# A change to a kernel

A Trainium2 kernel in Tile. Each change is traced through the code before it is run; then its result is given, and at the end why.

## The inputs

From the reference program:

~~~python
D_MODEL = 1024
BATCH = 1
SEQ = 2048
DEPTH = 1
CTX_LEN = 256
GRID_W = 64
D_MIX = D_MODEL
D_CONV = D_MIX // 4
CONV_K = 31
D_SSM = D_MIX // 2
SSM_HEAD_DIM = 64
SSM_HEADS = D_SSM // SSM_HEAD_DIM
SSM_GROUPS = 2
SSM_STATE = 128
SSM_CONV_K = 4
SSM_CHUNK = 64
D_XBC = D_SSM + 2 * SSM_GROUPS * SSM_STATE
D_POOL = D_MIX - D_CONV - D_SSM
POOL_WINDOWS = (2, 4, 8, 16)
POOL_GROUP = D_POOL // len(POOL_WINDOWS)
D_FF = 2816
FFN_K = 3
IN_SPLITS = (D_CONV, 2 * D_CONV, 2 * D_CONV + D_SSM, 2 * D_CONV + D_SSM + D_XBC, 2 * D_CONV + D_SSM + D_XBC + 2 * SSM_HEADS)
IN_COLS = IN_SPLITS[-1] + D_POOL
N_MOD = 6
DEEPNORM_ALPHA = (2.0 * DEPTH) ** 0.25
DEEPNORM_BETA = (8.0 * DEPTH) ** -0.25
LN_EPS = 1e-5
RMS_EPS = 1e-5
DT_MIN = 1e-3
DT_MAX = 1e-1
kernel_name = 'hybrid_conv_ssd_pool_dit_block'
F32 = jnp.float32
~~~

The reference program's inputs, by name, type and shape:

~~~text
x: float32 [1, 2048, 1024]
c: float32 [1, 1024]
ctx: float32 [1, 256, 1024]
c_ctx: float32 [1024]
w_mod: float32 [1, 1024, 6144]
b_mod: float32 [1, 6144]
w_in: float32 [1, 1024, 2320]
conv_dw_w: float32 [1, 31, 256]
conv_dw_b: float32 [1, 256]
conv_ln_g: float32 [1, 256]
conv_ln_b: float32 [1, 256]
conv_pw_w: float32 [1, 256, 256]
conv_pw_b: float32 [1, 256]
ssm_conv_w: float32 [1, 2, 4, 1024]
ssm_conv_b: float32 [1, 2, 1024]
ssm_dt_bias: float32 [1, 2, 8]
ssm_A_log: float32 [1, 2, 8]
ssm_D: float32 [1, 2, 8]
ssm_norm_g: float32 [1, 512]
pool_w: float32 [1, 4, 64, 64]
pool_scale: float32 [1, 256]
w_out: float32 [1, 1024, 1024]
ln1_g: float32 [1, 1024]
ln1_b: float32 [1, 1024]
w_up: float32 [1, 1024, 5632]
ffn_dw_w: float32 [1, 3, 3, 2816]
ffn_dw_b: float32 [1, 2816]
w_down: float32 [1, 2816, 1024]
ln2_g: float32 [1, 1024]
ln2_b: float32 [1, 1024]
~~~

## The kernel

This version passes the check below. Parts that the changes do not touch are left out, as marked.

~~~python
from contextlib import ExitStack
import concourse.bass as bass
import concourse.tile as tile
from concourse import mybir
from concourse.masks import make_identity
F32 = mybir.dt.float32
F32R = mybir.dt.float32r
AL = mybir.AluOpType
AF = mybir.ActivationFunctionType
PSUM = bass.MemoryType.PSUM
P = 128
SEQ = 2048
# ... lines 13 to 15 left out
DSSM = 512
DFF = 2816
NF = DFF // P
CH = 512
NCH = SEQ // CH
NSUB = CH // P
HEADS = 8
TAPS = 31
# ... lines 24 to 26 left out
GW = 64
SB = 2
CUT = 704
YB = 3
LAG = TAPS // 2
COLS = [
    ("dw_w", 2 * TAPS), ("dw_b", 2), ("ln_g", 2), ("ln_b", 2), ("pw_b", 2),
    ("sc_w", 2 * 8 * 4), ("sc_b", 2 * 8), ("p_scale", 2), ("p_inv", 2),
# ... lines 35 to 42 left out
class Kern:
    def __init__(self, tc, t, scratch):
        self.tc, self.nc, self.t, self.s = tc, tc.nc, t, scratch
    def run(self):
        tc, t = self.tc, self.t
        with ExitStack() as es:
            self.cp = es.enter_context(tc.tile_pool(name="cp", bufs=1))
# ... lines 50 to 75 stand in the diff
            self.p3 = e3.enter_context(tc.tile_pool(name="p3", bufs=2, reuse_waits="tile"))
            for _ in self.mix(NCH - 1, cat):
                pass
            self.ffn_pre()
            hs = self.ffn_h2(NCH - 1)
            for c in reversed(range(1, NCH)):
# ... lines 82 to 88 stand in the diff
            e2.close()
            e1.close()
            self.pd = es.enter_context(tc.tile_pool(name="pd", bufs=1, side="right", reuse_waits="tile"))
            wd = []
            for f, _ in enumerate(self.ffn_up(0, hs)):
                if f % 2:
                    wd.append(self.down_w(0, f // 2))
            e3.close()
            eb.close()
            self.dn = es.enter_context(tc.tile_pool(name="dn", bufs=8, space=PSUM, reuse_waits="tile"))
# ... lines 99 to 104 stand in the diff
    def bank(self, pool, name):
        return pool.tile([P, 512], F32, tag="b", name=name)
    def col(self, n, i):
        return self.cols[:, COFF[n] + i : COFF[n] + i + 1]
    def split(self, src, hi, lo):
        nc = self.nc
        nc.scalar.activation(hi, src, AF.Copy)
        nc.gpsimd.tensor_tensor(lo, src, hi.bitcast(F32), AL.subtract)
    def load_w(self, src, name):
        w = self.wp.tile([P, 1024], F32, tag="wraw", name=f"wr_{name}")
        hi = self.wp.tile([P, 1024], F32R, tag="whi", name=f"wh_{name}", bufs=3)
        lo = self.wp.tile([P, 1024], F32R, tag="wlo", name=f"wl_{name}", bufs=3)
        self.nc.sync.dma_start(w.rearrange("p (k t) -> p k t", k=2) if len(src.shape) == 3 else w, src)
        self.split(w, hi, lo)
        return hi, lo
    def mm3(self, out, a, b, first, last):
        nc = self.nc
        nc.tensor.matmul(out, a[0], b[0], start=first, stop=False)
        nc.tensor.matmul(out, a[0], b[1], start=False, stop=False)
        nc.tensor.matmul(out, a[1], b[0], start=False, stop=last)
    def rstd(self, out, var, pool, n, name, scale=1.0, eps=LN_EPS, np_=P):
        nc = self.nc
        v = pool.tile([P, n], F32, tag=f"rv{n}", name=f"rv_{name}")[:np_]
        nc.vector.tensor_scalar(v, var, scale, eps, AL.mult, AL.add)
# ... lines 129 to 133 left out
        nc.vector.tensor_scalar(q, q, -0.5, 1.5, AL.mult, AL.add)
# ... lines 135 to 148 left out
    def ssd_consts(self):
# ... lines 150 to 164 left out
        nc.vector.tensor_scalar(self.Arow, self.Arow, -1.0, 0.0, AL.mult, AL.add)
        self.acol = {}
        self.state = [None, None]
    def mod_first(self):
# ... lines 169 to 173 left out
        with tc.tile_pool(name="pm", bufs=2) as pm:
            for q in range(2):
                js = slice(4 * q, 4 * q + 4)
                bank = self.bank(self.mm, f"mod{q}")
                acc = [pm.tile([P, 512], F32, tag=f"ma{m}", name=f"ma{q}_{m}", bufs=1) for m in range(2)]
                for k in range(KD):
                    w = pm.tile([P, 1024], F32, tag="wm", name=f"wm{q}_{k}", bufs=8)
                    nc.sync.dma_start(w, t["w_mod"][q, k])
                    nc.tensor.matmul(bank[0:2, :], self.scol[:, k, :], w[:, 512:1024], start=(k == 0), stop=(k == KD - 1))
                    for m in range(2):
                        sk = self.scol[:, k, m : m + 1]
                        if k == 0:
                            nc.vector.tensor_scalar(acc[m], w[:, 0:512], sk, 0.0, AL.mult, AL.add)
                        else:
                            nc.vector.scalar_tensor_tensor(acc[m], w[:, 0:512], sk, acc[m], AL.mult, AL.add)
                row = pm.tile([2, 512], F32, tag="mrow", name=f"mrow{q}")
                nc.scalar.activation(row, bank[0:2, :], AF.Copy)
                tp = self.bank(self.si, f"modT{q}")
                for j in range(4):
                    nc.tensor.transpose(tp[:, 2 * j : 2 * j + 2], row[:, j * P : (j + 1) * P], self.ident[0:2, 0:2])
                    for m in range(2):
                        o = 8 + 4 * j + 2 * m
                        nc.tensor.matmul(tp[:, o : o + 2], acc[m][:, j * P : (j + 1) * P], self.ones[:, 0:2], start=True, stop=True)
                bq = [bm[:, g, js].unsqueeze(2).to_broadcast([P, 4, 2]) for g in range(2)]
                nc.vector.tensor_tensor(mc[:, 0, js, :], tp[:, 8:24].rearrange("p (j m b) -> p j m b", m=2, b=2)[:, :, :, 0], bq[0], AL.add)
                nc.vector.scalar_tensor_tensor(mc[:, 1, js, :], tp[:, 0:8].rearrange("p (j m) -> p j m", m=2), 1.0, bq[1], AL.add, AL.add)
# ... lines 200 to 208 stand in the diff
                nc.vector.tensor_scalar(acc, w, sk, 0.0, AL.mult, AL.add)
            else:
                nc.vector.scalar_tensor_tensor(tot if k == KD - 1 else acc, w, sk, acc, AL.mult, AL.add)
        ps = self.bank(self.lo, f"modp{q}")
        for j in range(4):
            nc.tensor.matmul(ps[:, 2 * j : 2 * j + 2], tot[:, j * P : (j + 1) * P], self.ones[:, 0:2], start=True, stop=True)
        nc.vector.tensor_tensor(
            self.modc2[:, 4 * q : 4 * q + 4], ps[:, 0:8].rearrange("p (j m) -> p j m", m=2)[:, :, 0],
            self.cols[:, COFF["bmod"] + 16 + 4 * q : COFF["bmod"] + 20 + 4 * q], AL.add)
    def mod_finish(self):
        nc = self.nc
        s1 = self.modc2[:, 16:24]
        nc.vector.tensor_scalar(s1, s1, 1.0, 1.0, AL.mult, AL.add)
        g1 = self.cols[:, COFF["ln1_g"] : COFF["ln1_g"] + 8]
        b1 = self.cols[:, COFF["ln1_b"] : COFF["ln1_b"] + 8]
        nc.vector.tensor_tensor(self.h2s, s1, g1, AL.mult)
        nc.vector.tensor_tensor(self.h2b, s1, b1, AL.mult)
        nc.vector.tensor_tensor(self.h2b, self.h2b, self.modc2[:, 8:16], AL.add)
        self.g1a = self.cp.tile([P, 8], F32, name="g1a")
        nc.vector.tensor_scalar(self.g1a, self.modc2[:, 0:8], 1.0 / ALPHA, 0.0, AL.mult, AL.add)
        for r, o in ((1, 24),):
            tp = self.bank(self.mm, f"grT{r}")
            nc.tensor.transpose(tp[0:8, 0:P], self.modc2[:, o : o + 8], self.ident)
            gr = self.p1.tile([8, P], F32, tag="grow", name=f"grow{r}", bufs=1)
            nc.vector.tensor_copy(gr, tp[0:8, 0:P])
            nc.sync.dma_start(self.s[f"g{r + 1}"][0].rearrange("(a b) -> a b", b=P), gr)
    def make_h(self, src, n, m, name):
        nc, p1 = self.nc, self.p1
        hs = []
        for k in range(KD):
            x = self.pc.tile([P, 512], F32, tag="xr", name=f"x_{name}_{k}", bufs=3)
            nc.sync.dma_start(x[:, :n], src(k))
            hi = self.ph.tile([P, 512], F32R, tag="hhi", name=f"hhi_{name}_{k}", bufs=8)
            lo = self.ph.tile([P, 512], F32R, tag="hlo", name=f"hlo_{name}_{k}", bufs=8)
            nc.scalar.activation(x[:, :n], x[:, :n], AF.Identity, bias=self.modc[:, k, m : m + 1], scale=self.modc[:, 8 + k, m : m + 1])
            self.split(x[:, :n], hi[:, :n], lo[:, :n])
            hs.append((hi, lo))
        return hs
    def proj(self, w, hs, n, name, order=tuple(range(KD))):
        ps = self.bank(self.mm, f"ps_{name}")
# ... lines 249 to 252 left out
    def conv4(self, out, raw, lo, n, d, j, name):
        nc = self.nc
        acc = self.pc.tile([P, 515], F32, tag="cacc", name=f"ca_{name}", bufs=3)
# ... lines 256 to 264 left out
    def dt_path(self, hs, n, key, name):
        nc, sp = self.nc, self.sp
        ns = n // P
        ps = self.bank(self.mm, f"dt_{name}")
# ... lines 269 to 277 left out
            return (self.p1 if tag[2] == "_" else sp).tile([P, cols], F32, tag=tag, name=f"{tag}_{name}", bufs=bufs)
# ... lines 279 to 287 left out
        nc.scalar.activation(e, e, AF.Exp, scale=-1.0)
# ... lines 289 to 305 left out
        cps = self.bank(self.si, f"cum_{name}")
# ... lines 307 to 326 left out
        rows = self.p1.tile([32, 2, P], F32, tag="arows", name=f"ar_{name}", bufs=1)
        V.tensor_copy(rows[0:nh], cps[0:nh, 256:512].rearrange("p (d l) -> p d l", d=2))
        return rows
    def ssd_in(self, d, key, s, ui, off, want_y, name):
        nc, sp = self.nc, self.sp
        dt, cum, ex = self.acol[key]
        sl = slice(off, off + P)
        def hb(v):
            return v.unsqueeze(2).to_broadcast([P, 8, 64])
        def h3(v):
# ... lines 337 to 343 stand in the diff
            nc.scalar.activation(E, E, AF.Exp, scale=-1.0)
        bps = self.bank(self.si, f"bps_{name}")
        for g in range(2):
            nc.tensor.transpose(bps[:, g * P : (g + 1) * P], ui[4 + g][:, sl], self.ident)
# ... lines 348 to 357 stand in the diff
            r["E"] = E
# ... lines 359 to 370 stand in the diff
            r["C"] = [ui[6 + g][:, sl] for g in range(2)]
        r["btm"], r["xde"] = btm, xde
        return r
    def ssd_out(self, d, key, s, r, name):
        nc, sp = self.nc, self.sp
        dt, cum, ex = self.acol[key]
        def hb(v):
            return v.unsqueeze(2).to_broadcast([P, 8, 64])
        def h3(v):
            return v.rearrange("p (h e) -> p h e", h=8)
        st = self.state[d]
        sps = self.bank(self.so, f"st_{name}")
        for g in range(2):
            nc.tensor.matmul(sps[:, g * 256 : (g + 1) * 256], r["btm"][:, g * P : (g + 1) * P], r["xde"][:, g * 256 : (g + 1) * 256], start=True, stop=True)
        new = (sp if d else self.p1).tile([P, 512], F32, tag=f"state{d}", name=f"state_{name}")
        if st is None:
            nc.vector.tensor_copy(new, sps)
        else:
            nc.gpsimd.tensor_tensor(h3(new), h3(st), hb(ex[:, 1, d, s, :]), AL.mult)
            nc.vector.tensor_tensor(new, new, sps, AL.add)
        self.state[d] = new
        if "E" not in r:
            return None
# ... lines 394 to 400 stand in the diff
        for h in range(8):
            nc.tensor.matmul(yd[:, h * 64 : (h + 1) * 64], r["E"][:, h, :], r["xdt"][:, h * 64 : (h + 1) * 64], start=True, stop=True)
        nc.vector.tensor_tensor(y, y, yd, AL.add)
        return y
    def ctx_part(self):
        nc, t, p1 = self.nc, self.t, self.p1
        n = CTX
        hs = self.make_h(lambda k: t["ctxT"][k], n, 1, "ctx")
        uf = []
        for j in range(6):
            ps = self.proj(self.load_w(t["w_x"][j], f"cx{j}"), hs, n, f"cx{j}")
# ... lines 412 to 414 left out
            nc.scalar.activation(raw[:, 3 : 3 + n], ps[:, :n], AF.Copy)
            f = self.p1.tile([P, 512], F32, tag="uf", name=f"uf_cx{j}", bufs=8)
            self.conv4(f[:, :n], raw, 0, n, 0, j, f"cxf{j}")
            self.conv4(f[:, n : 2 * n], raw, 3, n, 1, j, f"cxb{j}")
            uf.append(f)
        self.dt_path(hs, n, "x", "ctx")
        for i in range(2):
            for d, s, o in ((0, i, i * P), (1, 1 - i, n + (1 - i) * P)):
                nm = f"c{d}_{i}"
                self.ssd_out(d, "x", s, self.ssd_in(d, "x", s, uf, o, False, nm), nm)
    def sweep1(self):
        nc, t, p1 = self.nc, self.t, self.p1
        wd = self.pc.tile([P, 512], F32, tag="xr", name="wd_raw", bufs=3)[:, 0:320].rearrange("p (k c) -> p k c", k=8)
        nc.sync.dma_start(wd, t["w_dt"])
        hi = p1.tile([P, 8, 40], F32R, name="wd_hi", bufs=1)
        lo = p1.tile([P, 8, 40], F32R, name="wd_lo", bufs=1)
        self.split(wd, hi, lo)
        self.wdt = (hi, lo)
        self.pw = self.sp.tile([P, 2, 256], F32, name="pw", bufs=1)
        nc.sync.dma_start(self.pw, t["conv_pw_w"].rearrange("(k p) c -> p k c", p=P))
        self.plw = self.sp.tile([P, 2, P], F32, name="plw", bufs=1)
        nc.sync.dma_start(self.plw, t["pool_w"])
        self.pedge = self.sp.tile([P, 2, 16], F32, name="pedge", bufs=1)
        nc.sync.dma_start(self.pedge, t["pool_edge"])
        self.ctx_part()
        self.hal = None
        zero = p1.tile([P, LAG], F32, name="zero", bufs=1)
        nc.gpsimd.memset(zero, 0.0)
# ... lines 443 to 464 stand in the diff
                nc.gpsimd.memset(raw[:, 0:3], 0.0)
            else:
                nc.gpsimd.tensor_copy(raw[:, 0:3], self.hal[:, j, :])
            nc.scalar.activation(raw[:, 3:515], ps, AF.Copy)
            if last:
# ... lines 470 to 472 left out
            f = self.p1.tile([P, 512], F32, tag="uf", name=f"uf{c}_{j}", bufs=8)
            self.conv4(f, raw, 0, n, 0, j, f"f{c}_{j}")
            uf[j] = f
            b = self.pc.tile([P, 515], F32, tag="ubc", name=f"ub{c}_{j}", bufs=2)
            i0 = 3 if c == 0 else 0
            m = 515 - i0 if last else 512 - i0
            self.conv4(b[:, :m], raw, i0, m, 1, j, f"b{c}_{j}")
# ... lines 480 to 516 stand in the diff
        for j in range(2):
# ... lines 518 to 523 stand in the diff
        for j in range(4):
            pz = self.proj(self.load_w(t["w_x"][14 + j], f"z{c}_{j}"), hs, n, f"z{c}_{j}")
# ... lines 526 to 531 stand in the diff
                nc.tensor.transpose(tp[:, j * P : (j + 1) * P], zt[j][:, i * P : (i + 1) * P], self.ident)
# ... lines 533 to 566 stand in the diff
                if k % 6 == 0:
                    yield
            accs.append(out)
        mv = self.lp.tile([P, 4, 2], F32, tag="cmv", name=f"cmv{c}")
        cv = []
        for q in (0, 2):
            tp = self.bank(self.lo, f"ct{c}_{q}")
            for s in range(2):
# ... lines 575 to 581 stand in the diff
                cv.append(x)
                st = self.lp.tile([P, 6], F32, tag="cst", name=f"cst{c}_{q}_{s}")
                nc.vector.bn_stats(st, x)
                nc.vector.bn_aggr(mv[:, q + s, :], st)
        rs = self.lp.tile([P, 4], F32, tag="crs", name=f"crs{c}")
        self.rstd(rs, mv[:, :, 1], self.lp, 4, f"c{c}")
        for s in range(4):
            nc.vector.tensor_scalar(cv[s], cv[s], mv[:, s, 0:1], rs[:, s : s + 1], AL.subtract, AL.mult)
        yield
        for j in range(2):
            bt = self.bank(self.lo, f"cb{c}_{j}")
            for s in range(4):
                nc.tensor.transpose(bt[:, s * P : (s + 1) * P], cv[s][:, j * P : (j + 1) * P], self.ident)
            nc.scalar.activation(accs[j], bt, AF.Silu, bias=self.col("ln_b", j), scale=self.col("ln_g", j))
        yield
        for m in range(2):
# ... lines 598 to 606 stand in the diff
        b = pb[:, j, :]
        s2 = cb.tile([P, 544], F32, tag="ps2", name=f"ps2_{c}_{j}", bufs=1)
        s4 = cb.tile([P, 544], F32, tag="ps4", name=f"ps4_{c}_{j}", bufs=1)
        def dbl(dst, src, i0, m, sh, p0=0):
            G.tensor_tensor(dst[p0:, i0 : i0 + m], src[p0:, i0 : i0 + m], src[p0:, i0 + sh : i0 + sh + m], AL.add)
        if j == 0:
            dbl(s2, b, 13, n + 2, 1)
            dbl(s4, s2, 13, n, 2, 64)
            parts = [(0, s2, 14), (64, s4, 13)]
        else:
            dbl(s2, b, 7, n + 14, 1)
            dbl(s4, s2, 7, n + 12, 2)
# ... lines 619 to 625 stand in the diff
                nc.vector.tensor_tensor(sm[pr, off : off + 8], sm[pr, off : off + 8], self.pedge[pr, j, 0:8], AL.mult)
            if c == NCH - 1:
                e = off + n - 8
                nc.vector.tensor_tensor(sm[pr, e : e + 8], sm[pr, e : e + 8], self.pedge[pr, j, 8:16], AL.mult)
# ... lines 630 to 636 stand in the diff
        self.nc.sync.dma_start(r, src.to_broadcast([P, n]))
# ... lines 638 to 651 stand in the diff
        for i in range(4):
            cat[2 + i] = (ybh[:, i, :], ybl[:, i, :])
# ... lines 654 to 662 stand in the diff
            yf = p2.tile([P, 512], F32, tag="yf", name=f"yfr{nm}", bufs=YB)
# ... lines 664 to 671 stand in the diff
            rs = p2.tile([P, 1], F32, tag="yrs", name=f"yrs{nm}")
            self.rstd(rs, sq, p2, 1, f"y{nm}", scale=1.0 / DSSM, eps=RMS_EPS)
            nc.vector.scalar_tensor_tensor(yf, yf, rs, self.ngr, AL.mult, AL.mult)
            tp = self.bank(self.lo, f"yt{nm}")
            for i in range(4):
                nc.tensor.transpose(tp[:, i * P : (i + 1) * P], yf[:, i * P : (i + 1) * P], self.ident)
            tp3 = tp.rearrange("p (i l) -> p i l", i=4)
            ts = slice(s * P, (s + 1) * P)
# ... lines 680 to 696 stand in the diff
            yield from self.mix_rows(c, cat)
    def mix_rows(self, c, cat):
        nc, t = self.nc, self.t
        cs = slice(c * CH, (c + 1) * CH)
        xs = self.mx.tile([P, 4, 1024], F32, tag="xt", name=f"xt{c}", bufs=1)
        def turn(f):
            tp = self.bank(self.lo, f"rT{c}_{f}")
            for i in range(4):
                nc.tensor.transpose(tp[:, i * P : (i + 1) * P], rt[f][:, i * P : (i + 1) * P], self.ident)
# ... lines 706 to 712 stand in the diff
            rt.append(x)
            if f:
                turn(f - 1)
            yield
        turn(7)
        for i in range(4):
            x = xs[:, i, :]
            mv, rs = self.ln_stat(x, self.lp, f"l1_{c}_{i}", LN_EPS / ALPHA ** 2)
            nc.vector.tensor_scalar(x, x, mv[:, 0:1], rs, AL.subtract, AL.mult)
            nc.sync.dma_start(self.s[f"x1n{c}"][i * P : (i + 1) * P, :], x)
        yield
        for f in range(8):
            tp = self.bank(self.lo, f"ht{c}_{f}")
            for i in range(4):
                nc.tensor.transpose(tp[:, i * P : (i + 1) * P], xs[:, i, f * P : (f + 1) * P], self.ident)
            h = self.lp.tile([P, 512], F32, tag="ctv", name=f"h2_{c}_{f}")
            nc.scalar.activation(h, tp, AF.Identity, bias=self.h2b[:, f : f + 1], scale=self.h2s[:, f : f + 1])
            nc.sync.dma_start(self.s[f"h2T{c}"][f], h)
            if f % 4 == 3:
                yield
# ... lines 733 to 742 left out
    def ffn_pre(self):
        nc, p3 = self.nc, self.p3
        self.gbuf = []
        for i in range(3):
            g = p3.tile([P, 12, 66], F32, name=f"gbuf{i}", bufs=1)
            nc.gpsimd.memset(g, 0.0)
            self.gbuf.append(g)
        self.gi = 0
    def ffn_rows(self):
# ... lines 752 to 755 left out
        for r in (self.agr, self.abr):
            nc.gpsimd.tensor_scalar(r, r, ALPHA, 0.0, AL.mult, AL.add)
        self.l2g = self.row(p4, t["ln_rows"][2:3, :], "l2g")
        self.l2b = self.row(p4, t["ln_rows"][3:4, :], "l2b")
    def ffn_h2(self, c):
        nc, p3 = self.nc, self.p3
        n = CH if c == NCH - 1 else CH + P
        hs = []
        for k in range(KD):
            h = p3.tile([P, CH + P], F32, tag="h2r", name=f"h2r{c}_{k}")
# ... lines 766 to 773 stand in the diff
    def ffn_up(self, c, hs):
        nc, t, p3 = self.nc, self.t, self.p3
        n = CH if c == NCH - 1 else CH + P
        v0 = P if c else 0
        spans = [(v0, n - v0)] if c else [(0, n // 2), (n // 2, n // 2)]
        for f in range(NF):
            G = self.gbuf[self.gi % 3]
            self.gi += 1
            if c < NCH - 1:
                car = p3.tile([P, 3, GW], F32, tag="car", name=f"car{c}_{f}", bufs=3)
                nc.sync.dma_start(car, self.s[f"gc{c + 1}"][f])
            w = self.load_w(t["w_up"][f, 0], f"ug{c}_{f}")
            ps = self.bank(self.mm, f"ug{c}_{f}")
            for k in range(KD):
                self.mm3(ps, [v[:, k * P : (k + 1) * P] for v in w], [v[:, 0:CH] for v in hs[k]], k == 0, k == KD - 1)
            nc.scalar.activation(G[:, 1:9, 1:65], ps.rearrange("p (r w) -> p r w", w=GW), AF.Copy)
            if c < NCH - 1:
# ... lines 791 to 793 left out
            accf = p3.tile([P, CH + P], F32, tag="fg", name=f"fg{c}_{f}")
            wc = [self.col("f_w", f * 9 + i) for i in range(9)]
            for o, m in spans:
                r0, nr = 1 + o // GW, m // GW
                acc = self.bank(self.cv, f"fa{c}_{f}_{o}")[:, :m].rearrange("p (r w) -> p r w", w=GW)
                nc.scalar.activation(acc, G[:, r0 : r0 + nr, 1:65], AF.Identity, bias=self.col("f_b", f), scale=wc[4])
                for i in range(9):
                    if i != 4:
                        dr, dc = r0 - 1 + i // 3, i % 3
                        nc.vector.scalar_tensor_tensor(acc, G[:, dr : dr + nr, dc : dc + GW], wc[i], acc, AL.mult, AL.add)
                nc.scalar.activation(accf[:, o - v0 : o - v0 + m], acc.rearrange("p r w -> p (r w)"), AF.Gelu_apprx_tanh)
            w = self.load_w(t["w_up"][f, 1], f"uv{c}_{f}")
            g = p3.tile([P, CH + P], F32, tag="g", name=f"g{c}_{f}", bufs=3)
            for o, m in spans:
                ps = self.bank(self.mm, f"uv{c}_{f}_{o}")[:, :m]
# ... lines 809 to 815 left out
    def down_w(self, hf, kp):
        nc = self.nc
        w = self.wp.tile([P, 1024], F32, tag="wraw", name=f"wr_d{hf}_{kp}")
        hi = self.pd.tile([P, 1024], F32R, tag="dh", name=f"dh{hf}_{kp}", bufs=NF // 2)
        lo = self.pd.tile([P, 1024], F32R, tag="dl", name=f"dl{hf}_{kp}", bufs=NF // 2)
# ... lines 821 to 823 left out
    def ffn_down(self, wd):
        nc, p4 = self.nc, self.p4
        part = {}
        for hf in range(2):
            hsl = slice(hf * 512, (hf + 1) * 512)
            for c in reversed(range(NCH)):
                end = hf == 1 and c == 0
                acc = [self.bank(self.dn, f"d{c}_{hf}_{i}") for i in range(4)]
# ... lines 832 to 853 left out
                for i in range(4):
                    if hf == 0:
                        m = part[c, i] = p4.tile([P, 512], F32, tag="part", name=f"fm{c}_{i}", bufs=16)
                        nc.vector.tensor_tensor(m, acc[i], self.g2r[:, hsl], AL.mult)
                    else:
                        r = rs[i]
                        nc.vector.tensor_tensor(r[:, 0:512], r[:, 0:512], part[c, i], AL.add)
                        m = p4.tile([P, 512], F32, tag="fm", name=f"fn{c}_{i}")
                        nc.vector.tensor_tensor(m, acc[i], self.g2r[:, hsl], AL.mult)
                        (nc.gpsimd if end else nc.vector).tensor_tensor(r[:, hsl], r[:, hsl], m, AL.add)
# ... lines 864 to 867 left out
    def res_row(self, c, i):
# ... lines 869 to 872 left out
        nc.vector.tensor_tensor(r, r, self.abr, AL.add)
        return r
    def finish_row(self, c, i, r):
        nc, t = self.nc, self.t
        mv, rsd = self.ln_stat(r, self.lp, f"l2_{c}_{i}")
        r0 = c * CH + i * P
        if c > 0:
            nc.vector.scalar_tensor_tensor(r, r, mv[:, 0:1], self.l2g, AL.subtract, AL.mult)
            nc.vector.scalar_tensor_tensor(r, r, rsd, self.l2b, AL.mult, AL.add)
        else:
            nb = self.lp.tile([P, 1], F32, tag="lnb", name=f"nb{c}_{i}")
            nc.vector.scalar_tensor_tensor(nb, mv[:, 0:1], -1.0, rsd, AL.mult, AL.mult)
            nc.scalar.activation(r, r, AF.Identity, bias=nb, scale=rsd)
            for e, a, b in ((nc.vector, 0, CUT), (nc.gpsimd, CUT, 1024)):
                e.tensor_tensor(r[:, a:b], r[:, a:b], self.l2g[:, a:b], AL.mult)
                e.tensor_tensor(r[:, a:b], r[:, a:b], self.l2b[:, a:b], AL.add)
        nc.sync.dma_start(t["out"][r0 : r0 + P, :], r)
SCRATCH = {
    "ub": (8, P, SEQ), "g1": (1, D), "g2": (1, D), "br": (4, P, SEQ + 2 * LAG),
# ... lines 892 to 898 stand in the diff
    import numpy as np
    def a(n):
        return np.asarray(inp[n], dtype=np.float32) if np.asarray(inp[n]).dtype != np.float32 else np.asarray(inp[n])
# ... lines 902 to 968 left out
def build(arrays, debug=()):
# ... lines 970 to 973 left out
    with tile.TileContext(nc, schedule_with_timeline_sim=True) as tc:
        with tc.tile_pool(name="scr", bufs=1, space=bass.MemoryType.DRAM) as dp:
# ... lines 976 to 989 left out
~~~

## The check

Each version is built for the chip and then run in the instruction-level simulator with its race detector on. The run must end, and the outputs must be finite and agree with the reference within bounds. A version can fail by a data race, a semaphore race, a deadlock, NaN or inf, wrong values, a read of memory that it has not written, or a refusal by the build. The simulator fills memory that was never written with NaN and refuses most reads of bytes that still belong to an earlier tile. Tile gives a tile its slot at its first write; tiles of one tag take their slots in the order in which the code first writes them, while other ready work may be reordered; a deadlock over slots is found when the kernel is built.

## Change 1, to the kernel above

~~~diff
--- before.py
+++ after.py
@@ -50,26 +50,27 @@
             self.wp = es.enter_context(tc.tile_pool(name="wp", bufs=2))
             self.lp = es.enter_context(tc.tile_pool(name="lp", bufs=2))
             ea, eb = ExitStack(), ExitStack()
-            self.banks(ea, (("mm", 4), ("si", 1), ("so", 2), ("lo", 1)))
+            self.banks(ea, (("mm", 3), ("cc", 1), ("si", 1), ("so", 2), ("lo", 1)))
             self.consts()
+            self.cbs = ExitStack()
             e1, e2, e3, e4, e5 = (ExitStack() for _ in range(5))
             self.sp = e1.enter_context(tc.tile_pool(name="sp", bufs=2, side="right"))
             self.ssd_consts()
             self.pc = e5.enter_context(tc.tile_pool(name="pc", bufs=2, side="right"))
             self.mod_first()
-            self.p1 = self.ss = e4.enter_context(tc.tile_pool(name="p1", bufs=2))
+            self.p1 = e4.enter_context(tc.tile_pool(name="p1", bufs=2))
             e7 = ExitStack()
-            self.ph = e7.enter_context(tc.tile_pool(name="ph", bufs=8))
-            self.sweep1()
+            self.ph = e7.enter_context(tc.tile_pool(name="ph", bufs=12))
+            self.sd = [self.p1, self.p1]
+            tail, side = self.sweep1()
             e5.close()
             e7.close()
-            self.p2 = e2.enter_context(tc.tile_pool(name="p2", bufs=2, side="right", reuse_waits="tile"))
+            self.p2 = e2.enter_context(self.right("p2"))
             self.ngr = self.row(self.p2, t["norm_row"], "ngr")
             cat = [None] * 8
-            for _ in self.bwd(NCH - 1, cat):
-                pass
-            for _ in self.branches(NCH - 1, cat, self.p1, (self.mm, self.mm)):
-                pass
+            with self.right("ss") as self.sd[1]:
+                for _ in self.merge(tail, self.bwd(NCH - 1, cat, NSUB), side):
+                    pass
             e4.close()
             ea.close()
             self.banks(eb, (("mm", 3), ("cv", 2), ("si", 1), ("so", 1), ("lo", 1)))
@@ -82,7 +83,8 @@
                 side = self.back(c - 1)
                 for f, _ in enumerate(self.ffn_up(c, hs)):
                     next(side, None)
-                    next(side, None)
+                    if c == NCH - 1 or f % 2:
+                        next(side, None)
                 for _ in side:
                     pass
                 hs = self.ffn_h2(c - 1)
@@ -99,6 +101,15 @@
             self.p4 = es.enter_context(tc.tile_pool(name="p4", bufs=2, reuse_waits="tile"))
             self.ffn_rows()
             self.ffn_down(wd)
+    def right(self, name):
+        return self.tc.tile_pool(name=name, bufs=2, side="right", reuse_waits="tile")
+    def merge(self, *gens):
+        gens = list(gens)
+        while gens:
+            for g in list(gens):
+                if next(g, gens) is gens:
+                    gens.remove(g)
+            yield
     def banks(self, es, what):
         for n, b in what:
             setattr(self, n, es.enter_context(self.tc.tile_pool(name=n, bufs=b, space=PSUM, reuse_waits="tile")))
@@ -200,9 +211,9 @@
     def mod_half(self, q):
         nc, t, p1 = self.nc, self.t, self.p1
         acc = self.bank(self.lo, f"macp{q}")
-        tot = self.p1.tile([P, 512], F32, tag="c31", name=f"macc{q}", bufs=4)
+        tot = self.p1.tile([P, 512], F32, tag="c31", name=f"macc{q}", bufs=3)
         for k in range(KD):
-            w = self.p1.tile([P, 512], F32, tag="c31", name=f"wm2_{q}_{k}", bufs=4)
+            w = self.p1.tile([P, 512], F32, tag="c31", name=f"wm2_{q}_{k}", bufs=3)
             nc.sync.dma_start(w, t["w_mod2"][q, k])
             sk = self.scol[:, k, 0:1]
             if k == 0:
@@ -337,7 +348,7 @@
             return v.rearrange("p (h e) -> p h e", h=8)
         r = {}
         if want_y:
-            E = self.ss.tile([P, 8, P], F32, tag="E", name=f"E_{name}", bufs=SB)
+            E = self.sd[d].tile([P, 8, P], F32, tag="E", name=f"E_{name}", bufs=SB)
             nc.sync.dma_start(E, self.s[f"arow{key}"][d, s].unsqueeze(0).to_broadcast([P, 8, P]))
             for h in range(8):
                 nc.scalar.activation(E[:, h, :], E[:, h, :], AF.Relu, bias=cum[:, d, s, h : h + 1], scale=-1.0)
@@ -348,10 +359,10 @@
         if want_y:
             for g in range(2):
                 nc.tensor.matmul(bps[:, 256 + g * P : 256 + (g + 1) * P], ui[4 + g][:, sl], ui[6 + g][:, sl], start=True, stop=True)
-        btm = self.ss.tile([P, 256], F32, tag="btm", name=f"btm_{name}", bufs=SB)
+        btm = self.sd[d].tile([P, 256], F32, tag="btm", name=f"btm_{name}", bufs=SB)
         nc.scalar.activation(btm, bps[:, 0:256], AF.Copy)
         if want_y:
-            gtm = self.ss.tile([P, 2, P], F32, tag="gtm", name=f"gtm_{name}", bufs=2)
+            gtm = self.sd[d].tile([P, 2, P], F32, tag="gtm", name=f"gtm_{name}", bufs=2)
             nc.vector.tensor_tensor(gtm, bps[:, 256:512].rearrange("p (g l) -> p g l", g=2), self.tri[:, d, :].unsqueeze(1).to_broadcast([P, 2, P]), AL.mult)
             E4 = E.rearrange("p (g h) l -> p g h l", g=2)
             nc.vector.tensor_tensor(E4, E4, gtm.unsqueeze(2).to_broadcast([P, 2, 4, P]), AL.mult)
@@ -359,12 +370,12 @@
         xps = self.bank(self.si, f"xps_{name}")
         for i in range(4):
             nc.tensor.transpose(xps[:, i * P : (i + 1) * P], ui[i][:, sl], self.ident)
-        xde = self.ss.tile([P, 512], F32, tag="xde", name=f"xde_{name}", bufs=SB)
+        xde = self.sd[d].tile([P, 512], F32, tag="xde", name=f"xde_{name}", bufs=SB)
         nc.vector.tensor_tensor(h3(xde), h3(xps), hb(ex[:, 2, d, s, :]), AL.mult)
         if want_y:
-            xdt = self.ss.tile([P, 512], F32, tag="xdt", name=f"xdt_{name}", bufs=SB)
+            xdt = self.sd[d].tile([P, 512], F32, tag="xdt", name=f"xdt_{name}", bufs=SB)
             nc.vector.tensor_tensor(h3(xdt), h3(xps), hb(dt[:, d, s, :]), AL.mult)
-            xD = self.ss.tile([P, 512], F32, tag="xD", name=f"xD_{name}", bufs=SB)
+            xD = self.sd[d].tile([P, 512], F32, tag="xD", name=f"xD_{name}", bufs=SB)
             nc.scalar.activation(xD, xps, AF.Copy)
             nc.gpsimd.tensor_tensor(h3(xD), h3(xD), hb(self.drow[:, d, :]), AL.mult)
             r["xdt"], r["xD"] = xdt, xD
@@ -394,7 +405,7 @@
         yo = self.bank(self.so, f"yo_{name}")
         for g in range(2):
             nc.tensor.matmul(yo[:, g * 256 : (g + 1) * 256], r["C"][g], st[:, g * 256 : (g + 1) * 256], start=True, stop=True)
-        y = self.ss.tile([P, 512], F32, tag="y", name=f"y_{name}")
+        y = self.sd[d].tile([P, 512], F32, tag="y", name=f"y_{name}", bufs=NSUB if d else 2)
         nc.vector.tensor_tensor(h3(y), h3(yo), hb(ex[:, 0, d, s, :]), AL.mult)
         nc.gpsimd.tensor_tensor(y, y, r["xD"], AL.add)
         yd = self.bank(self.so, f"yd_{name}")
@@ -443,22 +454,56 @@
         for q in range(4):
             for o in (0, LAG + SEQ):
                 nc.sync.dma_start(self.s["br"][q, :, o : o + LAG], zero)
+        side = self.mods()
         for c in range(NCH):
-            self.chunk(c)
-            if c == 0:
-                self.mod_finish()
-    def chunk(self, c):
+            side = self.chunk(c, side)
+        return side
+    def mods(self):
+        for q in range(8):
+            self.mod_half(q)
+            yield
+        self.mod_finish()
+    def scan_fwd(self, c, uf):
+        ins = {}
+        def fwd(s):
+            ins[s] = self.ssd_in(0, c, s, uf, s * P, True, f"f{c}_{s}")
+        def out(s):
+            y = self.ssd_out(0, c, s, ins[s], f"f{c}_{s}")
+            self.nc.sync.dma_start(self.s[f"yf{c}"][s * P : (s + 1) * P, :], y)
+        fwd(0)
+        yield
+        for s in range(NSUB):
+            if s + 1 < NSUB:
+                fwd(s + 1)
+                yield
+            out(s)
+            yield
+    def chunk(self, c, side):
         nc, t, p1 = self.nc, self.t, self.p1
         n = CH
         last = c == NCH - 1
+        def tick():
+            next(side, None)
         hs = self.make_h(lambda k: t["xT"][k, :, c * CH : (c + 1) * CH], n, 0, f"c{c}")
         rows = self.dt_path(hs, n, c, f"c{c}")
         for d in range(2):
             nc.sync.dma_start(self.s[f"arow{c}"][d].rearrange("s h l -> (s h) l"), rows[:, d, :])
-        self.glu(c, hs)
+        tick()
+        for _ in self.glu(c, hs):
+            tick()
+        conv = self.branches(c, p1, self.cc) if last else None
+        if last:
+            side = self.merge(side, conv, conv)
+        for _ in self.ppool(c, hs):
+            tick()
+        for _ in self.zproj(c, hs):
+            tick()
+        if c and not last:
+            for _ in side:
+                pass
         hal = None if last else p1.tile([P, 8, 3], F32, tag="hal", name=f"hal{c}")
         uf = [None] * 8
-        for qi, j in enumerate((4, 5, 6, 7, 0, 1, 2, 3)):
+        for j in (4, 5, 6, 7, 0, 1, 2, 3):
             ps = self.proj(self.load_w(t["w_x"][j], f"x{c}_{j}"), hs, n, f"x{c}_{j}")
             raw = self.pc.tile([P, 518], F32, tag="raw", name=f"raw{c}_{j}", bufs=3)
             if c == 0:
@@ -480,37 +525,31 @@
             t0 = c * CH - 3 + i0
             nc.sync.dma_start(self.s["ub"][j, :, t0 : t0 + m], b[:, :m])
             if c == 0:
-                self.mod_half(qi)
+                tick()
         self.hal = hal
-        def fwd(s):
-            nm = f"f{c}_{s}"
-            ins[s] = self.ssd_in(0, c, s, uf, s * P, True, nm)
-        def out(s):
-            y = self.ssd_out(0, c, s, ins[s], f"f{c}_{s}")
-            nc.sync.dma_start(self.s[f"yf{c}"][s * P : (s + 1) * P, :], y)
-        ins = {}
-        self.ppool(c, hs)
-        for s in range(SB - 1):
-            fwd(s)
-        if not last:
-            self.zproj(c, hs)
-        for s in range(NSUB):
-            out(s)
-            if s + SB - 1 < NSUB:
-                fwd(s + SB - 1)
+        if c == 0:
+            for _ in side:
+                pass
+        scan = self.scan_fwd(c, uf)
         if last:
-            self.zproj(c, hs)
+            return scan, conv
+        if c == NCH - 2:
+            return scan
+        conv = self.branches(c, p1, self.cc)
+        return self.merge(scan, conv, conv)
     def glu(self, c, hs):
         nc, t, p1, n = self.nc, self.t, self.p1, CH
         gl = p1.tile([P, 2, CH], F32, tag="gl", name=f"gl{c}")
         for j in range(2):
             pg = self.proj(self.load_w(t["w_x"][10 + j], f"g{c}_{j}"), hs, n, f"g{c}_{j}")
             sg = p1.tile([P, 512], F32, tag="z", name=f"sg{c}_{j}")
+            yield
             nc.scalar.activation(sg, pg, AF.Tanh, scale=0.5)
             nc.vector.tensor_scalar(sg, sg, 0.5, 0.5, AL.mult, AL.add)
             pv = self.proj(self.load_w(t["w_x"][8 + j], f"a{c}_{j}"), hs, n, f"a{c}_{j}")
             nc.vector.tensor_tensor(gl[:, j, :], pv, sg, AL.mult)
             nc.sync.dma_start(self.s["br"][j, :, LAG + c * CH : LAG + (c + 1) * CH], gl[:, j, :])
+            yield
     def ppool(self, c, hs):
         nc, t, p1, n = self.nc, self.t, self.p1, CH
         pb = p1.tile([P, 2, CH], F32, tag="gl", name=f"pb{c}")
@@ -518,6 +557,7 @@
             pp = self.proj(self.load_w(t["w_x"][12 + j], f"p{c}_{j}"), hs, n, f"p{c}_{j}")
             nc.scalar.activation(pb[:, j, :], pp, AF.Copy)
             nc.sync.dma_start(self.s["br"][2 + j, :, LAG + c * CH : LAG + (c + 1) * CH], pb[:, j, :])
+            yield
     def zproj(self, c, hs):
         nc, t, p1, n = self.nc, self.t, self.p1, CH
         zt = []
@@ -526,6 +566,7 @@
             z = p1.tile([P, 512], F32, tag="zt", name=f"zt{c}_{j}", bufs=4)
             nc.scalar.activation(z, pz, AF.Copy)
             zt.append(z)
+            yield
         for i in range(4):
             tp = self.bank(self.lo, f"zT{c}_{i}")
             for j in range(4):
@@ -533,34 +574,30 @@
             z = p1.tile([P, 512], F32, tag="z", name=f"zs{c}_{i}", bufs=2)
             nc.scalar.activation(z, tp, AF.Silu)
             nc.sync.dma_start(self.s[f"zs{c}"][i * P : (i + 1) * P, :], z)
-    def branches(self, c, cat, cb, banks):
+            yield
+    def branches(self, c, cb, bank):
         nc = self.nc
         t0 = c * CH
-        win = []
-        for q in range(2):
-            b = cb.tile([P, 2, CH + 2 * LAG], F32, tag="win", name=f"win{c}_{q}")
+        def win(q):
+            b = cb.tile([P, 2, CH + 2 * LAG], F32, tag="win", name=f"win{c}_{q}", bufs=1)
             nc.sync.dma_start(b, self.s["br"][2 * q : 2 * q + 2, :, t0 : t0 + CH + 2 * LAG].rearrange("j p t -> p j t"))
-            win.append(b)
-        yield
-        yield from self.conv_branch(c, cat, cb, win[0], banks)
+            return b
+        yield from self.conv_branch(c, cb, win(0), bank)
+        b = win(1)
         for j in range(2):
-            self.pool_branch(c, cat, cb, win[1], j)
-            yield
-    def high_low(self, ps, cat, j, name, **kw):
-        nc = self.nc
-        y = self.lp.tile([P, 512], F32, tag="ctv", name=f"y_{name}")
-        nc.scalar.activation(y, ps, **kw)
-        hi = self.p2.tile([P, 512], F32R, tag="yah", name=f"yh_{name}", bufs=4)
-        lo = self.p2.tile([P, 512], F32R, tag="yal", name=f"yl_{name}", bufs=4)
-        self.split(y, hi, lo)
-        cat[j] = (hi, lo)
-    def conv_branch(self, c, cat, cb, gl, banks):
+            self.pool_branch(c, cb, b, j)
+            yield
+    def keep(self, cb, ps, c, q, **kw):
+        y = cb.tile([P, 512], F32, tag="cvt", name=f"ya{c}_{q}")
+        self.nc.scalar.activation(y, ps, **kw)
+        self.nc.sync.dma_start(self.s[f"yac{c}"][q], y)
+    def conv_branch(self, c, cb, gl, bank):
         nc = self.nc
         accs = []
         for j in range(2):
             w = [self.col("dw_w", j * TAPS + k) for k in range(TAPS)]
-            out = cb.tile([P, CH], F32, tag="c31", name=f"c31_{c}_{j}", bufs=4)
-            acc = self.bank(banks[j], f"c31p_{c}_{j}")
+            out = cb.tile([P, CH], F32, tag="c31", name=f"c31_{c}_{j}", bufs=3)
+            acc = self.bank(bank, f"c31p_{c}_{j}") if bank else out
             nc.scalar.activation(acc, gl[:, j, 0:CH], AF.Identity, bias=self.col("dw_b", j), scale=w[0])
             for k in range(1, TAPS):
                 nc.vector.scalar_tensor_tensor(out if k == TAPS - 1 else acc, gl[:, j, k : k + CH], w[k], acc, AL.mult, AL.add)
@@ -575,7 +612,7 @@
                 for j in range(2):
                     o = s * 256 + j * P
                     nc.tensor.transpose(tp[:, o : o + P], accs[j][:, (q + s) * P : (q + s + 1) * P], self.ident)
-            v = self.lp.tile([P, 512], F32, tag="ctv", name=f"ctv{c}_{q}")
+            v = cb.tile([P, 512], F32, tag="cvt", name=f"ctv{c}_{q}")
             nc.scalar.activation(v, tp, AF.Copy)
             for s in range(2):
                 x = v[:, s * 256 : (s + 1) * 256]
@@ -598,9 +635,9 @@
             ps = self.bank(self.lo, f"pw{c}_{m}")
             for k in range(2):
                 nc.tensor.matmul(ps, self.pw[:, k, m * P : (m + 1) * P], accs[k], start=(k == 0), stop=(k == 1))
-            self.high_low(ps, cat, m, f"a{c}_{m}", func=AF.Identity, bias=self.col("pw_b", m), scale=1.0)
+            self.keep(cb, ps, c, m, func=AF.Identity, bias=self.col("pw_b", m), scale=1.0)
         yield
-    def pool_branch(self, c, cat, cb, pb, j):
+    def pool_branch(self, c, cb, pb, j):
         nc = self.nc
         G = nc.gpsimd
         n = CH
@@ -619,7 +656,7 @@
             dbl(s2, s4, 7, n + 8, 4)
             dbl(s4, s2, 7, n, 8, 64)
             parts = [(0, s2, 11), (64, s4, 7)]
-        r = cb.tile([P, CH], F32, tag="c31", name=f"pr{c}_{j}", bufs=4)
+        r = cb.tile([P, CH], F32, tag="c31", name=f"pr{c}_{j}", bufs=3)
         for p0, sm, off in parts:
             pr = slice(p0, p0 + 64)
             if c == 0:
@@ -630,7 +667,7 @@
             nc.vector.scalar_tensor_tensor(r[pr, :], sm[pr, off : off + n], self.cols[pr, COFF["p_inv"] + j : COFF["p_inv"] + j + 1], b[pr, LAG : LAG + n], AL.mult, AL.subtract)
         ps = self.bank(self.lo, f"pl{c}_{j}")
         nc.tensor.matmul(ps, self.plw[:, j, :], r, start=True, stop=True)
-        self.high_low(ps, cat, 6 + j, f"c{c}_{j}", func=AF.Copy, scale=self.col("p_scale", j))
+        self.keep(cb, ps, c, 2 + j, func=AF.Copy, scale=self.col("p_scale", j))
     def row(self, pool, src, name):
         n = src.shape[-1]
         r = pool.tile([P, n], F32, name=name, bufs=1)
@@ -638,14 +675,25 @@
         return r
     def back(self, c):
         cat = [None] * 8
-        def pool(name):
-            return self.tc.tile_pool(name=name, bufs=2, side="right", reuse_waits="tile")
-        with pool("cb") as cb:
-            yield from self.branches(c, cat, cb, (self.si, self.so))
-        with pool("ss") as self.ss:
-            yield from self.bwd(c, cat)
+        if c == NCH - 2:
+            self.cb = self.cbs.enter_context(self.right("cb"))
+            side = self.branches(c, self.cb, None)
+        else:
+            side = iter(())
+        with self.right("ss") as self.sd[1]:
+            yield from self.merge(self.bwd(c, cat, 0), side, side)
+        self.cbs.close()
         yield from self.mix(c, cat)
-    def bwd(self, c, cat):
+    def yac(self, c, cat):
+        nc = self.nc
+        for j in (0, 1, 6, 7):
+            yr = self.mx.tile([P, 512], F32, tag="yac", name=f"yac{c}_{j}")
+            nc.sync.dma_start(yr, self.s[f"yac{c}"][j if j < 2 else j - 4])
+            hi = self.mx.tile([P, 512], F32R, tag="yah", name=f"yah{c}_{j}", bufs=4)
+            lo = self.mx.tile([P, 512], F32R, tag="yal", name=f"yal{c}_{j}", bufs=4)
+            self.split(yr, hi, lo)
+            cat[j] = (hi, lo)
+    def bwd(self, c, cat, lag):
         nc, p2 = self.nc, self.p2
         ybh = p2.tile([P, 4, 512], F32R, tag="ybh", name=f"ybh{c}", bufs=1)
         ybl = p2.tile([P, 4, 512], F32R, tag="ybl", name=f"ybl{c}", bufs=1)
@@ -654,9 +702,11 @@
         ins = {}
         def first(s):
             t0 = c * CH + s * P
-            u = self.ss.tile([P, 8, P], F32, tag="ur", name=f"ubr{c}_{s}")
+            u = self.sd[1].tile([P, 8, P], F32, tag="ur", name=f"ubr{c}_{s}")
             nc.scalar.dma_start(u, self.s["ub"][:, :, t0 : t0 + P].rearrange("j p t -> p j t"))
             ins[s] = self.ssd_in(1, c, s, [u[:, j, :] for j in range(8)], 0, True, f"b{c}_{s}")
+        def scan(s):
+            ins[s] = self.ssd_out(1, c, s, ins[s], f"b{c}_{s}")
         def rest(s):
             nm = f"{c}_{s}"
             rs_ = slice(s * P, (s + 1) * P)
@@ -664,8 +714,7 @@
             nc.sync.dma_start(yf, self.s[f"yf{c}"][rs_, :])
             zs = p2.tile([P, 512], F32, tag="yf", name=f"zsr{nm}", bufs=YB)
             nc.sync.dma_start(zs, self.s[f"zs{c}"][rs_, :])
-            y = self.ssd_out(1, c, s, ins[s], f"b{nm}")
-            nc.vector.tensor_tensor(yf, yf, y, AL.add)
+            nc.vector.tensor_tensor(yf, yf, ins[s], AL.add)
             nc.vector.tensor_tensor(yf, yf, zs, AL.mult)
             sq = p2.tile([P, 1], F32, tag="sq", name=f"sq{nm}")
             nc.scalar.activation(zs, yf, AF.Square, accum_out=sq)
@@ -680,17 +729,22 @@
             nc.scalar.activation(ybh[:, :, ts], tp3, AF.Copy)
             nc.vector.tensor_tensor(ybl[:, :, ts], tp3, ybh[:, :, ts].bitcast(F32), AL.subtract)
         order = list(reversed(range(NSUB)))
-        for s in order[: SB - 1]:
-            first(s)
-            yield
+        first(order[0])
+        yield
         for n, s in enumerate(order):
-            if n + SB - 1 < NSUB:
-                first(order[n + SB - 1])
+            if n + 1 < NSUB:
+                first(order[n + 1])
                 yield
+            scan(s)
+            if not lag:
+                rest(s)
+            yield
+        for s in order if lag else ():
             rest(s)
             yield
     def mix(self, c, cat):
-        with self.tc.tile_pool(name="mx", bufs=2, side="right", reuse_waits="tile") as self.mx:
+        with self.right("mx") as self.mx:
+            self.yac(c, cat)
             if c < NCH - 1:
                 yield
                 yield
@@ -706,7 +760,7 @@
             nc.scalar.activation(xs[:, :, f * P : (f + 1) * P], tp.rearrange("p (i l) -> p i l", i=4), AF.Copy)
         rt = []
         for f in range(8):
-            x = self.mx.tile([P, 512], F32, tag="rt", name=f"rt{c}_{f}", bufs=3)
+            x = self.mx.tile([P, 512], F32, tag="rt", name=f"rt{c}_{f}", bufs=2)
             nc.sync.dma_start(x, t["xT"][f, :, cs])
             ps = self.proj(self.load_w(t["w_o"][f], f"o{c}_{f}"), cat, CH, f"o{c}_{f}", (0, 1, 6, 7, 2, 3, 4, 5))
             nc.vector.scalar_tensor_tensor(x, ps, self.g1a[:, f : f + 1], x, AL.mult, AL.add)
@@ -766,8 +820,8 @@
             nc.sync.dma_start(h[:, 0:CH], self.s[f"h2T{c}"][k])
             if n > CH:
                 nc.sync.dma_start(h[:, CH:n], self.s[f"h2T{c + 1}"][k, :, 0:P])
-            hi = p3.tile([P, CH + P], F32R, tag="h2h", name=f"h2h{c}_{k}", bufs=12)
-            lo = p3.tile([P, CH + P], F32R, tag="h2l", name=f"h2l{c}_{k}", bufs=12)
+            hi = p3.tile([P, CH + P], F32R, tag="h2h", name=f"h2h{c}_{k}", bufs=11)
+            lo = p3.tile([P, CH + P], F32R, tag="h2l", name=f"h2l{c}_{k}", bufs=11)
             self.split(h[:, :n], hi[:, :n], lo[:, :n])
             hs.append((hi, lo))
         return hs
@@ -892,7 +946,7 @@
 }
 for _c in range(NCH):
     SCRATCH.update({
-        f"yf{_c}": (CH, DSSM), f"zs{_c}": (CH, DSSM), f"h2T{_c}": (8, P, CH),
+        f"yf{_c}": (CH, DSSM), f"zs{_c}": (CH, DSSM), f"yac{_c}": (4, P, CH), f"h2T{_c}": (8, P, CH),
         f"x1n{_c}": (CH, D), f"gs{_c}": (NF, P, CH), f"gc{_c}": (NF, P, 3, GW), f"arow{_c}": (2, NSUB, HEADS, P),
     })
 def layout(inp):
~~~

### Trace

1. The hunks in order.
- `run`: PSUM pools become mm 3, cc 1, si 1, so 2, lo 1. `ph` gets default `bufs=12`. `sd` replaces `ss`. The last forward scan is merged with `bwd`.
- Second `run` hunk: `back` gets fewer nexts when c < NCH-1. Helpers `right` and `merge` are added.
- `mod_half`: tag `c31` goes from 4 to 3 slots.
- `ssd_in` and `ssd_out`: pools come from `sd[d]`, and `y` has 4 slots for d=1.
- `sweep1` and `chunk`: `mods`, `scan_fwd` and `branches` become side generators, advanced by `tick()`.
- `glu`, `ppool`, `zproj`: yields are added.
- `branches`, `conv_branch`, `pool_branch`: `win` has 1 slot, `c31` 3, `cvt` 2. Results go to DRAM `yac{c}`.
- `back`, `yac`, `bwd`, `mix`: chunk 2's branches run in `cb`, `yac` is read back, and the `rest` steps can lag.
- `rt` goes from 3 to 2 slots, `h2h`/`h2l` from 12 to 11. SCRATCH gains `yac`.

2. PSUM banks. 3+1+1+2+1 = 8, the number of 2 KiB banks per partition in the Trainium skill's PSUM page. The second set (3, 2, 1, 1, 1) is also 8. `cc` belongs to `ea`, which closes before `back`, and `back` calls `self.branches(c, self.cb, None)`, so `acc` becomes `out` in SBUF. No closed bank is used.

3. Does `c31` with three slots block in `mod_half`? The writes are w0 to w7, then `tot` at k=7. Each w is dead after its own step, while the running sum sits in a `lo` bank. At k=7 only w7 and `tot` are needed. Bank `lo` is released by the step writing `tot`, before `ps` is written. In `conv_branch` two `c31` tiles are live, and `pr` comes after their last use. It closes.

4. Does `mods` finish with its tiles safe? Chunk 0 ticks before the x loop: 1 after `dt_path`, 4 in `glu`, 2 in `ppool`, 8 in `zproj`. Tick 9 runs `mod_finish`. A `mod_half` has no yield inside, and `zproj` yields only after `nc.scalar.activation(z, tp, AF.Silu)` has read its `lo` bank. The suspended `pg` of `glu` holds one of three `mm` banks. It closes.

5. Are `uf` slots reused too early? `scan_fwd` yields once after `fwd(0)`, then 2+2+2+1, so 8 times. In chunks 1 and 2 `if c and not last` drains the side before the x loop. In chunk 3 the scan of chunk 2 gets 5 nexts through `glu` and one per later tick until it ends; there are 15 ticks in all before the first new `uf`. Its 8 steps are emitted, so the eight slots are free in program order.

6. Can `merge` fail on a generator listed twice? An exhausted generator returns `gens`, and `gens.remove(g)` removes one entry. The second entry does the same. Both go, and the nexts are sequential, not reentrant. It closes.

7. Now the data that the side branches read. With `LAG = TAPS // 2` = 15 and CH = 512, a window is `self.s["br"][2 * q : 2 * q + 2, :, t0 : t0 + CH + 2 * LAG]`. For c=0 that is columns 0 to 541.
Writers of rows 0 and 1: the `zero` DMAs cover 0 to 14 and 2063 to 2077. `glu(0)` writes `LAG + c * CH : LAG + (c + 1) * CH`, columns 15 to 526. Columns 527 to 541 belong to `glu(1)`, starting at 15+512 = 527.

8. When is chunk 0's window read? `chunk(0)` ends with `conv = self.branches(c, p1, self.cc)` and `return self.merge(scan, conv, conv)`. Nothing of `conv` has run yet. In `chunk(1, side)` the order is `make_h`, `dt_path`, the `arow` DMAs, `tick()`, and only then `for _ in self.glu(c, hs)`. That tick is the first next on the merge. The loop `for g in list(gens)` calls next on scan (`fwd(0)`), then on `conv`.
The body of `branches` starts, and `yield from self.conv_branch(c, cb, win(0), bank)` evaluates `win(0)` before any yield. The DMA reading `br[0:2, :, 0:542]` is therefore emitted before `glu(1)` is entered. Its first write to `br` comes even later, after its first yield, and covers only row j=0.

9. Might dependency tracking repair the order? The read stands first in the code, so a later write of columns 527 to 541 is a write after a read and must wait for it. No earlier instruction writes those 15 columns. Reordering of ready work cannot supply the future value. The removed code ran `branches` only after `sweep1` had ended, when every column was filled. `br` is a single scratch tensor with no other initialisation in the printed lines. The window load therefore reads never-written DRAM on every schedule.

10. Are the bytes used? For k=16 the tap reads `gl[:, j, 16 : 528]`, whose last element is window column 527. Up to k=30 the taps reach column 541. The last 15 outputs of chunk 0 would take the unwritten fill, and the layer norm over channels and the `pw` matmul carry it to `yac0`.

11. The pool window. `conv_branch` yields 5 times per j (k = 6, 12, 18, 24, 30), so 10, plus 3, which is 13. With two nexts per tick, `win(1)` is reached at next 14, tick 7. Ticks 1 to 5 cover the first tick and `glu`, tick 6 follows `br[2]` and tick 7 follows `br[3]`. So `win(1)` has its halo just in time. Only `win(0)` is early.

12. Chunk 1's `conv` repeats the early read in chunk 2, at columns 1039 to 1053. Chunk 3's `conv` is merged after `glu(3)`, and its right halo is the zero edge. Chunk 2 is done in `back`, after all writes. Those two are sound.

13. The tail. `bwd(NCH - 1, cat, NSUB)` has 8 yields before its first `rest(3)`, so that comes in round 9. The tail scan stands first in the merge and writes `yf3` row block 3 in its 8th next. The order holds. Four `y` slots cover four held results. In `back`, `ss` closes before `cbs`, which matches their nesting on the right side.

14. `yac` names: writers use q = 0, 1, 2, 3, and readers map j = 0, 1, 6, 7 to 0, 1, 2, 3. These match. `high_low`'s tiles leave `p2` and similar ones enter `mx`. The full space total cannot be formed, since tiles of several pools are left out.

15. Weighing. No slot cycle or bank excess showed up that would stop the build. The early `win(0)` read of `br` columns 527 to 541 is certain on every schedule, and is met in the first tick of chunk 1. It should be reported as a read of memory never written. A NaN report would be the same fault. An unseen space limit is the lesser alternative.

Verdict before the run: it reads memory that it has not written, or goes out of bounds (chance of passing: 4 in 100).

### Result

The version produced NaN or inf.

~~~text
NonfiniteError: scr_br_60 has 3840 nan elements, 2.7675276752767526%
~~~

## Trying a fix

Steps 8 and 9 found this fault. The 3840 NaN elements in scr_br are 2 × 128 × 15, and 2.7675 percent is 3840 of the 2 × 128 × 542 elements in `win(0)`. Chunk 1's merge must begin after `glu(1)`; step 12's repeat needs the same move.

~~~diff
--- before.py
+++ after.py
@@ -492,6 +492,6 @@
         for _ in self.glu(c, hs):
             tick()
-        conv = self.branches(c, p1, self.cc) if last else None
-        if last:
+        if c:
+            conv = self.branches(c if last else c - 1, p1, self.cc)
             side = self.merge(side, conv, conv)
         for _ in self.ppool(c, hs):
@@ -534,8 +534,5 @@
         if last:
             return scan, conv
-        if c == NCH - 2:
-            return scan
-        conv = self.branches(c, p1, self.cc)
-        return self.merge(scan, conv, conv)
+        return scan
     def glu(self, c, hs):
         nc, t, p1, n = self.nc, self.t, self.p1, CH
~~~

Chunks 1 and 2 now emit `win(0)` after `glu(c, hs)` has written the halo. `win(1)` comes at the seventh later tick, after both `ppool` writes. The 15 branch steps fit in the 20 nexts of the ten remaining ticks, and the drain stays before the x loop. Tile sizes, slots and banks are unchanged. The main risk is a second fault hidden in the merged tail or in left-out lines. Chance of passing: 85 in 100.

The patched version passed the check.

The run confirms the cause, and no second fault showed behind it; the patched version was not run on a chip. The patch cures the fault: both window loads now follow the writes of their halo. It gives up the overlap of the branches of chunks 0 and 1 with the next chunk's `glu`. Dropping the five ticks up to the end of `glu` would also put the load later, but would delay the scan as well.

## Why change 1 failed

The rule, from the code: a chunk's window needs the first LAG columns of the next chunk, so its load has to stand after that chunk's writes to the rows of `br` that it loads. The earlier passing kernel called `branches` only after `sweep1()` had ended. A chip would be harmed: the last 15 conv outputs of chunk 0, and likewise of chunk 1, would use whatever DRAM held, since the value does not yet exist and no wait can supply it (not run).

The trace in hindsight. The forecast was right about the failure and its source, but the verdict named an unwritten read where the result is NaN or inf. Step 8 decided it: the first `tick()` of chunk 1 reads before `glu(1)` is entered. Step 15's "should be reported as a read of memory never written" is false as to the report, which is a `NonfiniteError`. Step 4's "yields only after" the Silu overlooks the four yields in the first loop of `zproj`; no `lo` bank of `zproj` is held there, so its conclusion stands. Recounted and holding: 9 ticks to `mod_finish`, 8 scan yields, 13 conv yields, `win(1)` at next 14, columns 1039 to 1053 for chunk 1. Step 12's second early read is the same fault, and the patched version has neither. Step 14's open space total is settled for both versions: the failing one was built before its run reported NaN, and the patched version, whose tiles and slots are the same, passed.

To carry over. When a side generator is moved ahead of the loop that fills its input, find the first `next` that runs its load, and check that every column of the window, the halo from the next chunk included, is written in code before that point.
